# A change to a kernel

A Trainium2 kernel in Tile for eight cores. Each change is traced through the code before it is run; then its result is given, and at the end why.

## The inputs

From the reference program:

~~~python
D_MODEL = 1024
BATCH = 1
SEQ = 128
DEPTH = 2
DEC_BATCH = 1
DEC_SEQ = 1024
PAST_LEN = 256
GRID_W = 64
N_MIXERS = 2
N_HYENA = (DEPTH + 1) // 2
N_MLA = DEPTH // 2
EPS = 1e-6
HY_WIDTH = D_MODEL
SHORT_CONV = 3
FILTER_BANDS = 16
FILTER_EMB = 1 + 2 * FILTER_BANDS
FILTER_HIDDEN = 64
FAST_DECAY_PCT = 0.3
SLOW_DECAY_PCT = 1.5
DECAY_TARGET = 1e-2
N_HEADS = 16
Q_LORA = 384
KV_LORA = 256
QK_NOPE = 64
QK_ROPE = 32
V_HEAD = 64
ROPE_THETA = 10000.0
Q_BLOCK = 128
MLA_IN = Q_LORA + KV_LORA + QK_ROPE + N_HEADS * V_HEAD
kernel_name = 'hybrid_hyena_mla_diffusion_step'
_drawn_inputs = setup_float32
def setup_float32(seed: int = 0) -> dict:
    key = jax.random.key(0)
    ks = iter(jax.random.split(key, 40))
    f32 = jnp.float32
    def nrm(shape, s=1.0):
        return jax.random.normal(next(ks), shape, f32) * s
    D = D_MODEL
    return {
        'x_prompt': nrm((BATCH, SEQ, D)),
        'x_sample': nrm((DEC_BATCH, DEC_SEQ, D)),
        'cache_ckv': nrm((DEC_BATCH, N_MLA, PAST_LEN, KV_LORA)),
        'cache_kpe': nrm((DEC_BATCH, N_MLA, PAST_LEN, QK_ROPE)),
        'c': nrm((DEC_BATCH, D)),
        'c_ctx': nrm((D,)),
        'norm_w': 1.0 + nrm((DEPTH, D), 0.02),
        'ada_w': nrm((DEPTH, D, 3 * D), 0.5 * D ** -0.5),
        'ada_b': nrm((DEPTH, 3 * D), 0.02),
        'hy_w_in': nrm((N_HYENA, D, 4 * HY_WIDTH), D ** -0.5),
        'hy_conv_w': nrm((N_HYENA, SHORT_CONV, 3 * HY_WIDTH), 0.5),
        'hy_conv_b': nrm((N_HYENA, 3 * HY_WIDTH), 0.02),
        'hy_f_w1': nrm((N_HYENA, FILTER_EMB, FILTER_HIDDEN), FILTER_EMB ** -0.5),
        'hy_f_b1': nrm((N_HYENA, FILTER_HIDDEN), 0.02),
        'hy_f_freq': 1.0 + nrm((N_HYENA, FILTER_HIDDEN), 0.1),
        'hy_f_w2': nrm((N_HYENA, FILTER_HIDDEN, FILTER_HIDDEN), FILTER_HIDDEN ** -0.5),
        'hy_f_b2': nrm((N_HYENA, FILTER_HIDDEN), 0.02),
        'hy_f_w3': nrm((N_HYENA, FILTER_HIDDEN, 2 * HY_WIDTH), FILTER_HIDDEN ** -0.5),
        'hy_f_bias': nrm((N_HYENA, HY_WIDTH), 0.1),
        'hy_w_out': nrm((N_HYENA, HY_WIDTH, D), HY_WIDTH ** -0.5),
        'mla_w_in': nrm((N_MLA, D, MLA_IN), D ** -0.5),
        'mla_q_norm': 1.0 + nrm((N_MLA, Q_LORA), 0.02),
        'mla_w_qb': nrm((N_MLA, Q_LORA, N_HEADS * (QK_NOPE + QK_ROPE)), Q_LORA ** -0.5),
        'mla_kv_norm': 1.0 + nrm((N_MLA, KV_LORA), 0.02),
        'mla_w_kvb': nrm((N_MLA, KV_LORA, N_HEADS * (QK_NOPE + V_HEAD)), KV_LORA ** -0.5),
        'mla_w_o': nrm((N_MLA, N_HEADS * V_HEAD, D), (N_HEADS * V_HEAD) ** -0.5),
        'final_norm': 1.0 + nrm((D,), 0.02),
    }
def setup_float32(seed=0):
    import zlib
    import numpy as np
    out = dict(_drawn_inputs(seed))
    spreads = {}
    factors = {'cache_ckv': 8.0,
     'cache_kpe': 8.0,
     'norm_w': 2.977,
     'hy_conv_b': 8.0,
     'hy_f_b1': 8.0,
     'hy_f_freq': 8.0,
     'hy_f_b2': 8.0,
     'hy_f_bias': 3.347,
     'mla_q_norm': 8.0,
     'mla_kv_norm': 7.321,
     'final_norm': 7.588}
    for name, (base, spread) in spreads.items():
        noise = np.random.default_rng([zlib.crc32(name.encode()), seed]).standard_normal(out[name].shape)
        drawn = base * np.exp(spread * noise) if base else spread * noise
        out[name] = __import__('jax').numpy.asarray(drawn.astype(out[name].dtype))
    for name, factor in factors.items():
        out[name] = (out[name] * factor).astype(out[name].dtype)
    return out
def setup_inputs():
    return {k: jnp.asarray(v).astype(jnp.bfloat16) for k, v in setup_float32(0).items()}
~~~

## The kernel

This version passes the check below. Parts that the changes do not touch are left out, as marked.

~~~python
import math
import ml_dtypes
import numpy as np
import concourse.bass as bass
from concourse import mybir
from concourse.kernels.custom_comms.operand import get_peer_info
from concourse.libnrt import PhysicalAddress, logical_to_physical_core_id
from concourse.kernels.custom_comms.mesh import tile_mesh_allgather_device, tile_mesh_alltoall_device
AF = mybir.ActivationFunctionType
ALU = mybir.AluOpType
AX = mybir.AxisListType
BF = mybir.dt.bfloat16
H = mybir.dt.float16
F32 = mybir.dt.float32
G8 = [list(range(8))]
EPS = 1e-6
bf16 = ml_dtypes.bfloat16
def input_shard_spec():
    m = ("core_a", "core_b", "hbm")
    return {
        "ada_w": (None, None, m),
        "ada_b": (None, m),
        "hy_f_bias": (None, m),
        "mla_w_qb": (None, None, m),
        "mla_w_kvb": (None, None, m),
    }
def _consts():
# ... lines 28 to 33 left out
    TF = np.stack([np.cos(ang(t, ke)), np.sin(ang(t, kse)), np.cos(ang(t, ko)), np.sin(ang(t, ko))])
    wce = np.where(m == 0, 1.0, 2.0) / 2048.0
    wo = np.full(512, 2.0 / 2048.0)
    TI = np.stack([(TF[0] * wce).T, (TF[1] * wce).T, (TF[2] * wo).T, (TF[3] * wo).T])
    an2 = lambda k: np.pi * np.outer(t, k) / 1024.0
    TH = np.stack([np.cos(an2(ke)), np.sin(an2(ke)), np.cos(an2(ko)), np.sin(an2(ko))])
# ... lines 40 to 46 left out
    P = np.stack(
# ... lines 48 to 62 left out
    P = np.concatenate([P, ex[None]])
# ... lines 64 to 66 left out
    def feats(L):
        f32 = np.float32
        tt = np.linspace(0.0, 1.0, L, dtype=f32)[:, None]
        w = (f32(2.0 * math.pi / L) * np.arange(L, dtype=f32))[:, None]
        bands = np.linspace(1e-4, 15, 16, dtype=f32)[None, :]
        z = np.concatenate([tt, np.cos(bands * w), -np.sin(bands * w)], axis=-1).astype(np.float32)
        return z.T
# ... lines 74 to 99 left out
def kernel(tc, ins, outs):
    nc = tc.nc
    V, S, T, P = nc.vector, nc.scalar, nc.tensor, nc.gpsimd
    C = {k: nc.inline_tensor(v, name="cst" + k) for k, v in _consts().items()}
    pid = nc.partition_id()
    c128 = bass.ds(pid * 128, 128)
    c16 = bass.ds(pid * 16, 16)
    c64a = bass.ds(pid * 64, 64)
    c64b = bass.ds(pid * 64 + 512, 64)
    with tc.sbuf_pool(name="main", bufs=1) as sb:
        def tl(shape, dt, name):
            return sb.tile(shape, dt, name=name)
        s1cm = tc.sbuf_pool(name="ph1", bufs=1)
        s1 = s1cm.__enter__()
        adaw = [s1.tile([128, 8, 384], BF, name="adaw%d" % l) for l in range(2)]
        small = tl([38, 128], BF, "small")
        small2 = tl([17, 128], BF, "small2")
        IB = tl([128, 2, 128], BF, "IB")
        PT = tl([128, 9, 128], H, "PT")
        IH = tl([128, 128], H, "IH")
        win = s1.tile([128, 8, 4, 128], BF, name="win")
        zf = s1.tile([99, 1152], BF, name="zf")
        fw1 = s1.tile([99, 64], BF, name="fw1")
        fw2 = s1.tile([64, 64], BF, name="fw2")
        fw3 = s1.tile([64, 2, 128], BF, name="fw3")
        fv3 = s1.tile([3, 64], BF, name="fv3")
        fb = s1.tile([1, 128], BF, name="fb")
        dec = s1.tile([128, 1152], H, name="dec")
        xoA = s1.tile([80, 1024], BF, name="xoA", tag="xoA")
        xoB = s1.tile([64, 1024], BF, name="xoB", tag="xoB")
# ... lines 130 to 135 left out
        wmi = sb.tile([128, 8, 672], BF, name="wmi", tag="wmi")
        def late_loads():
            for t_ in range(2):
                nc.sync.dma_start(
                    out=coT[64 + 32 * t_ : 96 + 32 * t_], in_=C["CO"][bass.ds(pid, 1), :, t_, :].rearrange("a p t -> (a p) t")
                )
            nc.sync.dma_start(out=wqb[:], in_=ins["mla_w_qb"][0].rearrange("(k p) n -> p k n", p=128))
            nc.sync.dma_start(out=wkv[:], in_=ins["mla_w_kvb"][0].rearrange("(k p) n -> p k n", p=128))
            nc.sync.dma_start(out=cck[:], in_=ins["cache_ckv"][0, 0].rearrange("(a p) d -> p a d", p=128))
            nc.sync.dma_start(out=ckp[:], in_=ins["cache_kpe"][0, 0].rearrange("(a p) d -> p a d", p=128))
        def tab(nm):
            t_ = s1.tile([128, 4, 4, 512], H, name=nm, tag="tab", bufs=2)
            nc.sync.dma_start(out=t_[:], in_=C[nm][:])
            return t_
        E = mybir.EngineType
        man = tc.manual_schedule(engines={E.PE, E.Activation, E.DVE, E.Pool, E.SP})
        man.__enter__()
        nc.sync.dma_start(out=small[0:8, :], in_=ins["c"][0].rearrange("(k p) -> k p", p=128))
        nc.scalar.dma_start(out=IB[:], in_=C["IB"][:])
        nc.sync.dma_start(out=small[8:16, :], in_=ins["c_ctx"][:].rearrange("(k p) -> k p", p=128))
        nc.scalar.dma_start(out=xoA[0:16, :], in_=ins["x_prompt"][0][c16, :])
        nc.sync.dma_start(out=xoA[16:80, :], in_=ins["x_sample"][0][c64a, :])
        nc.scalar.dma_start(out=small[16:22, :], in_=ins["ada_b"][:, :].rearrange("l (k p) -> (l k) p", p=128))
        nc.sync.dma_start(out=adaw[0][:], in_=ins["ada_w"][0].rearrange("(k p) n -> p k n", p=128))
        nc.scalar.dma_start(out=small[22:38, :], in_=ins["norm_w"][:, :].rearrange("l (k p) -> (l k) p", p=128))
        nc.scalar.dma_start(out=IH[:], in_=C["IH"][:])
        nc.sync.dma_start(out=zf[:], in_=C["ZF"][:])
        for j in range(3):
            nc.sync.dma_start(out=fw1[33 * j : 33 * j + 33, :], in_=ins["hy_f_w1"][0])
        nc.scalar.dma_start(out=fv3[0:1, :], in_=ins["hy_f_b1"][:, :])
        nc.scalar.dma_start(out=fv3[1:2, :], in_=ins["hy_f_freq"][:, :])
        nc.scalar.dma_start(out=fv3[2:3, :], in_=ins["hy_f_b2"][:, :])
        nc.scalar.dma_start(out=fw2[:], in_=ins["hy_f_w2"][0])
        nc.sync.dma_start(out=xoB[:], in_=ins["x_sample"][0][c64b, :])
        wsrc = ins["hy_w_in"][0].rearrange("(k p) (b c) -> p k b c", p=128, b=4)
        nc.sync.dma_start(out=win[:, :, 2, :], in_=wsrc[:, :, 2, c128])
        nc.sync.dma_start(out=dec[:], in_=C["DC"][bass.ds(pid, 1)].rearrange("a p t -> (a p) t"))
        identb, ones = IB[:, 0, :], IB[:, 1, :]
        ident = IH[:]
        altc, sgn = PT[:, 8, 0:1], PT[0:1, 8, :]
        rows = {"c": 0, "ab": 16, "nw": 22, "qn": 38, "kn": 41, "cw0": 43, "cw1": 46, "cw2": 49, "cb": 52}
        vecs = tl([128, 55], F32, "vecs")
        vec = lambda key, j=0: vecs[:, rows[key] + j : rows[key] + j + 1]
        epsc = tl([128, 1], F32, "epsc")
        V.memset(epsc[:], EPS)
# ... lines 181 to 187 left out
        A = tl([128, 2, 2, 8], F32, "A")
        rcv = tl([128, 8, 144], H, "rcv")
        snd = tl([128, 8, 144], H, "snd")
        xoT = tl([128, 8, 144], BF, "xoT")
        big = sb.tile([128, 4, 8, 144], H, name="big", tag="big")
        with tc.psum_pool(name="ps1", bufs=8) as ps:
            def pb(shape, dt, name):
                return ps.tile(shape, dt, name=name, tag="b")
            pv = pb([128, 38], BF, "pv")
            T.transpose(pv[:], small[:], identb[0:38, 0:38])
            V.tensor_copy(out=vecs[:, 0:38], in_=pv[:])
            sc = tl([128, 8, 2], H, "sc")
            S.activation(
                sc[:].rearrange("p k c -> p c k"), vecs[:, 0:16].rearrange("p (c k) -> p c k", c=2), AF.Silu
            )
            def ada_mine(l):
                pa = pb([128, 3, 2], F32, "pa")
                for b in range(3):
                    for k in range(8):
                        T.matmul(
                            pa[:, b, :], lhsT=adaw[l][:, k, b * 128 : (b + 1) * 128], rhs=sc[:, k, :],
                            start=(k == 0), stop=(k == 7),
                        )
                am = tl([128, 3, 2], F32, "am%d" % l)
                ab = vecs[:, rows["ab"] + 3 * l : rows["ab"] + 3 * l + 3]
                V.tensor_tensor(out=am[:], in0=pa[:], in1=ab.unsqueeze(2).to_broadcast([128, 3, 2]), op=ALU.add)
                return am
            ag = [tl([128, 8, 6], F32, "ag%d" % l) for l in range(2)]
            def ada_gather(l, am):
                tile_mesh_allgather_device(
                    tc, ag[l][:], am[:].rearrange("p b c -> p (b c)"), "R p f -> S p R f", replica_groups=G8
                )
            def ada_mods(l):
                agv = ag[l][:].rearrange("p r (b c) -> p r b c", b=3)
                for cnd in range(2):
                    V.tensor_copy(
                        out=mods[:, l, cnd, :].rearrange("p (r b) -> p r b", b=3), in_=agv[:, :, :, cnd]
                    )
                    V.scalar_tensor_tensor(
                        out=A[:, l, cnd, :], in0=mods[:, l, cnd, 8:16], scalar=1.0,
                        in1=vecs[:, rows["nw"] + 8 * l : rows["nw"] + 8 * l + 8], op0=ALU.add, op1=ALU.mult,
                    )
            zc = [(0, 512), (512, 512), (1024, 128)]
            ss = tl([128, 4], F32, "ss")
            rr = tl([128, 2], F32, "rr")
            hm = [s1.tile([128, 8, w], H, name="hm%d" % w) for w in (80, 64)]
            hg = [s1.tile([128, 8, 8, w], H, name="hg%d" % w, tag="hg%d" % w) for w in (80, 64)]
            fv = tl([64, 8], F32, "fv")
            M = 12582912.0
            hd = s1.tile([64, 1152], F32, name="hd", tag="fA")
            nn = s1.tile([64, 1152], F32, name="nn", tag="fB")
            hq = s1.tile([64, 2, 1152], H, name="hq", tag="fC")
            h2 = s1.tile([64, 1152], H, name="h2")
            hh = s1.tile([128, 2, 1156], H, name="hh")
            hp = s1.tile([128, 2, 2, 512], H, name="hp")
            nrm = tl([128, 6], F32, "nrm")
            own = ((xoA, 80), (xoB, 64))
            def sq(i):
                src, n_ = own[i]
                jk = s1.tile([128, 1024], BF, name="jk", bufs=1)
                S.activation(
                    jk[0:n_, 0:512], src[:, 0:512], AF.Square, scale=1.0 / 32, accum_out=ss[0:n_, 2 * i : 2 * i + 1]
                )
                jv = s1.tile([80, 512], BF, name="jv", tag="jv")
                V.scalar_tensor_tensor(
                    out=jv[0:n_], in0=src[:, 512:1024], scalar=1.0 / 1024, in1=src[:, 512:1024], op0=ALU.mult,
                    op1=ALU.mult, accum_out=ss[0:n_, 2 * i + 1 : 2 * i + 2],
                )
                P.tensor_scalar(
                    rr[0:n_, i : i + 1], ss[0:n_, 2 * i : 2 * i + 1], ss[0:n_, 2 * i + 1 : 2 * i + 2], EPS,
                    op0=ALU.add, op1=ALU.add,
                )
                P.tensor_tensor(out=rr[0:n_, i : i + 1], in0=rr[0:n_, i : i + 1], in1=mhalf[0:n_], op=ALU.pow)
            def nt(i):
                src, n_ = own[i]
                xh = s1.tile([80, 1024], H, name="xh", tag="xh", bufs=2)
                V.tensor_scalar(xh[0:n_], src[:], rr[0:n_, i : i + 1], None, op0=ALU.mult)
                px = pb([128, 8, 80], H, "px")
                for k in range(8):
                    T.transpose(px[:, k, 0:n_], xh[0:n_, k * 128 : (k + 1) * 128], ident[0:n_, 0:n_])
                V.tensor_copy(out=hm[i][:], in_=px[:, :, 0:n_])
            def xo(i):
                src, n_ = own[i]
                px = pb([128, 8, 80], BF, "px")
                for k in range(8):
                    T.transpose(px[:, k, 0:n_], src[:, k * 128 : (k + 1) * 128], identb[0:n_, 0:n_])
                S.copy(out=xoT[:, :, 80 * i : 80 * i + n_], in_=px[:, :, 0:n_])
            pf = {}
            def L1mm(i):
                o, w = zc[i]
                pf[i] = pb([64, 512], F32, "pf")
                T.matmul(pf[i][:, 0:w], lhsT=fw1[:], rhs=zf[:, o : o + w], start=True, stop=True)
            def L2mm(i):
                o, w = zc[i]
                pf[i] = pb([64, 512], F32, "pf")
                T.matmul(pf[i][:, 0:w], lhsT=fw2[:], rhs=hq[:, 0, o : o + w], start=True, stop=False)
                T.matmul(pf[i][:, 0:w], lhsT=fw2[:], rhs=hq[:, 1, o : o + w], start=False, stop=True)
            def La(i, b):
                o, w = zc[i]
                S.activation(hd[:, o : o + w], pf[i][:, 0:w], AF.Identity, scale=fv[:, 3:4], bias=fv[:, b : b + 1])
            def Lv(i):
                o, w = zc[i]
                V.tensor_scalar(nn[:, o : o + w], hd[:, o : o + w], M, -M, op0=ALU.add, op1=ALU.add)
                V.tensor_tensor(out=hd[:, o : o + w], in0=hd[:, o : o + w], in1=nn[:, o : o + w], op=ALU.subtract)
            def L1s(i):
                o, w = zc[i]
                S.activation(nn[:, o : o + w], hd[:, o : o + w], AF.Sin, scale=6.283185)
                S.activation(hq[:, 0, o : o + w], hd[:, o : o + w], AF.Sin, scale=6.283185)
                V.tensor_tensor(
                    out=hq[:, 1, o : o + w], in0=nn[:, o : o + w], in1=hq[:, 0, o : o + w], op=ALU.subtract
                )
            def L2s(i):
                o, w = zc[i]
                S.activation(h2[:, o : o + w], hd[:, o : o + w], AF.Sin, scale=6.283185)
            def hhmm(h, i):
                o, w = zc[i]
                pf["h", h, i] = pb([128, 512], F32, "pf")
                T.matmul(pf["h", h, i][:, 0:w], lhsT=fw3[:, h, :], rhs=h2[:, o : o + w], start=True, stop=True)
            def hhv(h, i):
                o, w = zc[i]
                oo = o if o < 1024 else 1028
                V.tensor_tensor(out=hh[:, h, oo : oo + w], in0=pf["h", h, i][:, 0:w], in1=dec[:, o : o + w], op=ALU.mult)
            def habs(h):
                jk = s1.tile([128, 1024], BF, name="jk", bufs=1)
                S.activation(jk[:], hh[:, h, 0:1024], AF.Abs, accum_out=nrm[:, h : h + 1])
                jk = s1.tile([128, 1024], BF, name="jk", bufs=1)
                S.activation(jk[:, 0:128], hh[:, h, 1028:1156], AF.Abs, accum_out=nrm[:, 2 + h : 3 + h])
            def hfold(h):
                for j, op in enumerate((ALU.add, ALU.subtract)):
                    V.tensor_tensor(out=hp[:, j, h, :], in0=hh[:, h, 0:512], in1=hh[:, h, 1024:512:-1], op=op)
            f3 = lambda t_: t_[:].rearrange("p r k t -> p r (k t)")
            f2 = lambda t_: t_[:].rearrange("p k t -> p (k t)")
            cccm = tc.collective(replica_groups=G8, shared_outs=[ag[0][:], f3(hg[0]), f3(hg[1])], sems=3)
            cc = cccm.__enter__()
            sq(0), sq(1)
            nt(0)
            am0 = ada_mine(0)
            nt(1)
            pat = "R p f -> S p R f"
            na = cc.remote_dma_broadcast_einops(
                ag[0][:], am0[:].rearrange("p b c -> p (b c)"), remote_sem=cc.sems[0], repeat=pat
            )
            n0 = cc.remote_dma_broadcast_einops(f3(hg[0]), f2(hm[0]), remote_sem=cc.sems[1], repeat=pat)
            n1 = cc.remote_dma_broadcast_einops(f3(hg[1]), f2(hm[1]), remote_sem=cc.sems[2], repeat=pat)
            V.tensor_copy(out=win[0:1, 0, 1, 0:1], in_=hm[1][0:1, 0, 0:1])
            nc.sync.dma_start(out=win[:, :, 1, :], in_=wsrc[:, :, 1, c128])
            nc.sync.dma_start(out=fw3[:], in_=ins["hy_f_w3"][0].rearrange("j (h c) -> j h c", h=2)[:, :, c128])
            nc.sync.dma_start(out=fb[:], in_=ins["hy_f_bias"][:, :])
# ... lines 336 to 343 left out
            for b in (3, 0):
                nc.sync.dma_start(out=win[:, :, b, :], in_=wsrc[:, :, b, c128])
            TH = tab("TH")
            nc.sync.dma_start(out=PT[:], in_=C["PT"][:])
            nc.sync.dma_start(out=adaw[1][:], in_=ins["ada_w"][1].rearrange("(k p) n -> p k n", p=128))
            TF = tab("TF")
# ... lines 350 to 352 left out
            wins = s1.tile([128, 8, 4, 128], H, name="wins")
            def mkwins(sl):
                for k in range(8):
                    V.tensor_scalar(wins[:, k, sl, :], win[:, k, sl, :], A[:, 0, 0, k : k + 1], None, op0=ALU.mult)
            bias = tl([128, 4], F32, "bias")
            def mkbias(bs):
                pbi = pb([128, 2], F32, "pbi")
                for i, b in enumerate(bs):
                    for k in range(8):
                        T.matmul(
                            pbi[:, i : i + 1], lhsT=win[:, k, b, :], rhs=shb[:, k : k + 1], start=(k == 0), stop=(k == 7)
                        )
                for i, b in enumerate(bs):
                    V.tensor_copy(out=bias[:, b : b + 1], in_=pbi[:, i : i + 1])
            u = s1.tile([128, 3, 1156], H, name="u")
            for c0, c1 in ((0, 1), (1025, 1027), (1155, 1156)):
                P.memset(u[:, :, c0:c1], 0.0)
            def pmm(b, i):
                o, w = zc[i]
                pf[b, i] = pb([128, 512], F32, "pf")
                for k in range(8):
                    r_ = hP[:, k, :] if i == 2 else hg[0][:, :, k, 16:80] if i == 0 else hg[1][:, :, k, :]
                    T.matmul(
                        pf[b, i][:, 0:w], lhsT=(wins if o < 1024 else win)[:, k, b, :], rhs=r_,
                        start=(k == 0), stop=(k == 7),
                    )
            def pev(b, i):
                o, w = zc[i]
                kw = dict(bias=bias[:, b : b + 1]) if o < 1024 else {}
                if b == 3:
                    oo = o if o < 1024 else 1026
                    S.activation(sgt[:, oo : oo + w], pf[b, i][:, 0:w], AF.Silu, **kw)
                else:
                    d = u[:, b, (1 + o if o < 1024 else 1027) :][:, 0:w]
                    S.activation(d, pf[b, i][:, 0:w], AF.Identity, **kw)
            def conv(b, out, m):
                S.activation(out, u[:, b, 1:1155], AF.Identity, scale=vec("cw1", b), bias=vec("cb", b))
                for j in (0, 2):
                    V.scalar_tensor_tensor(
                        out=out, in0=u[:, b, j : j + 1154], scalar=vec("cw%d" % j, b), in1=out, op0=ALU.mult, op1=ALU.add
                    )
                if m is not None:
                    V.tensor_tensor(out=m, in0=m, in1=out, op=ALU.mult)
            pfv = pb([64, 4], BF, "pfv")
            T.transpose(pfv[:, 0:3], fv3[:], identb[0:3, 0:3])
            V.tensor_copy(out=fv[:, 0:3], in_=pfv[:, 0:3])
            V.tensor_scalar(fv[:, 3:4], fv[:, 1:2], 1.0 / (2 * math.pi), None, op0=ALU.mult)
            V.tensor_tensor(out=fv[:, 4:5], in0=fv[:, 0:1], in1=fv[:, 3:4], op=ALU.mult)
            V.tensor_tensor(out=fv[:, 5:6], in0=fv[:, 2:3], in1=fv[:, 3:4], op=ALU.mult)
            L1mm(0), L1mm(1), L1mm(2)
            La(0, 4), La(1, 4), La(2, 4), Lv(0), L1s(0), Lv(1), L1s(1), Lv(2), L1s(2)
            xo(0), xo(1)
            cc.wait_inc(cc.sems[0], na, acquire=[ag[0][:]])
            cc.wait_inc(cc.sems[1], n0, acquire=[f3(hg[0])])
            cc.wait_inc(cc.sems[2], n1, acquire=[f3(hg[1])])
            cccm.__exit__(None, None, None)
            hP = s1.tile([128, 8, 128], H, name="hP", tag="xoA")
            L2mm(0), L2mm(1), L2mm(2)
            ada_mods(0)
            V.tensor_copy(out=shb[:], in_=mods[:, 0, 0, 0:8])
            mkwins(slice(2, 3)), mkbias((2,))
            La(0, 5), La(1, 5), La(2, 5), Lv(0), L2s(0), Lv(1), L2s(1), Lv(2), L2s(2)
            for k in range(8):
                P.tensor_scalar(
                    hP[:, k, :].rearrange("p (r t) -> p r t", r=8), hg[0][:, :, k, 0:16], A[:, 0, 1, k : k + 1],
                    mods[:, 0, 1, k : k + 1], op0=ALU.mult, op1=ALU.add,
                )
            for b in (3, 0):
                for k in range(8):
                    P.tensor_scalar(wins[:, k, b, :], win[:, k, b, :], A[:, 0, 0, k : k + 1], None, op0=ALU.mult)
            UC = s1.tile([128, 4496], H, name="UC")
            cvv = UC[:, 0:1154]
            z = UC[:, 1156:2310]
            sgt = UC[:, 2312:3466]
            uv = UC[:, 3468:4492].rearrange("p (a t) -> p a t", a=2)
            P.memset(sgt[:, 1024:1026], 0.0)
            pmm(2, 0), pev(2, 0), pmm(2, 1), pev(2, 1)
            hhmm(0, 0), hhmm(0, 1), hhmm(0, 2), mkwins(slice(1, 2)), mkbias((1,))
            hhv(0, 0), hhv(0, 1), hhv(0, 2), habs(0), hfold(0)
            pmm(1, 0), pev(1, 0)
            pv2 = pb([128, 17], BF, "pv")
            T.transpose(pv2[:], small2[:], identb[0:17, 0:17])
            V.tensor_copy(out=vecs[:, 38:55], in_=pv2[:])
            hhmm(1, 0), hhmm(1, 1), hhmm(1, 2)
            pmm(1, 1), hhv(1, 0), hhv(1, 1), hhv(1, 2), pev(1, 1), habs(1), hfold(1)
            V.reciprocal(nrm[:, 0:4], nrm[:, 0:4])
            V.tensor_scalar(nrm[:, 0:4], nrm[:, 0:4], 16.0, None, op0=ALU.mult)
            V.tensor_scalar(nrm[:, 4:6], nrm[:, 1:4:2], -1.0, None, op0=ALU.mult)
            dg = s1.tile([128, 6, 128], H, name="dg")
            for i in range(6):
                V.tensor_scalar(dg[:, i, :], ident, nrm[:, i : i + 1], None, op0=ALU.mult)
            pmm(2, 2), pev(2, 2), pmm(1, 2), pev(1, 2), mkbias((3, 0))
            conv(2, z, None)
            pmm(3, 0), pev(3, 0), pmm(3, 1), pev(3, 1), pmm(3, 2), pev(3, 2)
            conv(1, cvv, z)
            for a in range(2):
                V.tensor_tensor(
                    out=uv[:, a, :], in0=z[:, 0:512], in1=z[:, 1023:511:-1], op=(ALU.add, ALU.subtract)[a]
                )
            pmm(0, 0), pev(0, 0), pmm(0, 1), pev(0, 1), pmm(0, 2), pev(0, 2)
            am1 = ada_mine(1)
            TI = [s1.tile([128, 2, 4, 512], H, name="TI%d" % i, tag="hg%d" % w) for i, w in enumerate((80, 64))]
# ... lines 455 to 458 left out
            ffT = s1.tile([128, 4, 4, 128], H, name="ffT")
            for i in range(4):
                p = pb([128, 4, 128], F32, "pf")
                for j in range(4):
                    cs_ = slice(j * 128, (j + 1) * 128)
                    T.matmul(p[:, j, :], lhsT=hp[:, i % 2, 0, cs_], rhs=dg[:, 0, :], start=True, stop=False)
                    if i < 2 and j == 0:
                        T.matmul(p[:, j, :], lhsT=e0[:], rhs=fb[:], start=False, stop=False)
                    T.matmul(
                        p[:, j, :], lhsT=hp[:, i % 2, 1, cs_], rhs=dg[:, 1 if i < 2 else 4, :], start=False, stop=True
                    )
                S.copy(out=ffT[:, i], in_=p[:])
            fpT = s1.tile([128, 2, 128], H, name="fpT")
            p = pb([128, 2, 128], F32, "pf")
            e512 = s1.tile([1, 2, 128], H, name="e512")
            pe = pb([1, 2, 128], F32, "pf")
            for i in range(2):
                T.matmul(p[:, i, :], lhsT=hh[:, 0, 1028:1156], rhs=dg[:, 2, :], start=True, stop=False)
                if i == 0:
                    T.matmul(p[:, i, :], lhsT=e0[:], rhs=fb[:], start=False, stop=False)
                T.matmul(p[:, i, :], lhsT=hh[:, 1, 1028:1156], rhs=dg[:, 3 + 2 * i, :], start=False, stop=True)
                T.matmul(pe[:, i, :], lhsT=hh[:, 0, 512:513], rhs=dg[:, 0, :], start=True, stop=False)
                T.matmul(pe[:, i, :], lhsT=hh[:, 1, 512:513], rhs=dg[:, 1 + 3 * i, :], start=False, stop=True)
            V.tensor_copy(out=fpT[:], in_=p[:])
            S.copy(out=e512[:], in_=pe[:])
            conv(0, cvv, sgt)
            HH = s1.tile([128, 2, 2, 4, 128], H, name="HH")
            HB = s1.tile([128, 2, 4, 128], H, name="HB")
            def spectrum(gs):
                for g, src, par, ri, edge in gs:
                    p = pb([128, 4, 128], F32, "pf")
                    for i in range(4):
                        for kt in range(4):
                            T.matmul(
                                p[:, i, :], lhsT=TH[:, g, kt, i * 128 : (i + 1) * 128], rhs=ffT[:, src, kt, :],
                                start=(kt == 0), stop=(kt == 3 and edge is None),
                            )
                        if edge is not None:
                            T.matmul(p[:, i, :], lhsT=sgn, rhs=e512[:, edge, :], start=False, stop=True)
                    S.copy(out=HH[:, par, ri], in_=p[:])
# ... lines 499 to 506 left out
            uvT = s1.tile([128, 2, 4, 128], H, name="uvT", tag="uvT")
# ... lines 508 to 512 left out
            zpT = s1.tile([128, 128], H, name="zpT")
# ... lines 514 to 516 left out
            Hp = s1.tile([128, 3, 128], H, name="Hp")
# ... lines 518 to 528 left out
            Zp = s1.tile([128, 2, 128], H, name="Zp")
            S.copy(out=Zp[:], in_=pz[:])
            Yp = s1.tile([128, 4, 128], H, name="Yp")
# ... lines 532 to 538 left out
            ZZ = s1.tile([128, 2, 2, 512], H, name="ZZ", tag="fA")
            YY = s1.tile([128, 2, 2, 4, 128], H, name="YY", tag="fB")
            m1 = s1.tile([128, 2, 512], H, name="m1", tag="xh", bufs=2)
            m2 = s1.tile([128, 2, 512], H, name="m2", tag="xh", bufs=2)
            def forward(g, src, par, ri):
                p = pb([128, 4, 128], F32, "pf")
                for i in range(4):
                    for kt in range(4):
                        T.matmul(
                            p[:, i, :], lhsT=TF[:, g, kt, i * 128 : (i + 1) * 128], rhs=uvT[:, src, kt, :],
                            start=(kt == 0), stop=(kt == 3),
                        )
                S.copy(out=ZZ[:, par, ri, :], in_=p[:].rearrange("p i c -> p (i c)"))
            def product(par):
                for ci, m_ in ((0, m1), (1, m2)):
                    h_ = HH[:, par] if (ci == 0 or par == 1) else HB[:]
                    V.tensor_tensor(
                        out=m_[:], in0=h_.rearrange("p r i c -> p r (i c)"),
                        in1=ZZ[:, par, ci, :].unsqueeze(1).to_broadcast([128, 2, 512]), op=ALU.mult,
                    )
                yv = YY[:, par].rearrange("p r i c -> p r (i c)")
                V.tensor_tensor(out=yv[:, 0, :], in0=m1[:, 0, :], in1=m2[:, 1, :], op=ALU.subtract)
                V.tensor_tensor(out=yv[:, 1, :], in0=m1[:, 1, :], in1=m2[:, 0, :], op=ALU.add)
# ... lines 562 to 579 left out
            Qs = s1.tile([128, 512], F32, name="Qs", tag="fC")
            last_act = S.copy(out=Qs[:], in_=pQ[:])
            yy = s1.tile([128, 2, 512], H, name="yy", tag="uvT")
# ... lines 583 to 600 left out
        def tl2(shape, dt, name):
            return late.tile(shape, dt, name=name)
        wmg = late.tile([128, 8, 1024], BF, name="wmg", tag="wmg")
        csT = late.tile([96, 2, 1024], F32, name="csT", tag="csT")
# ... lines 605 to 617 left out
        K = tl2([128, 2, 1408], H, "K")
        Q = tl2([128, 2, 1152], H, "Q")
        VV = tl2([128, 11, 4, 64], H, "VV")
# ... lines 621 to 661 left out
        BUFS = {"s": 5, "v": 2, "g": 1}
        side_tag = ["s"]
        def pb(shape, dt, name, tag="s"):
            tag = "v" if tag == "v" else side_tag[-1]
            return ps.tile(shape, dt, name=name, tag=tag, bufs=BUFS[tag])
# ... lines 667 to 670 left out
        V.tensor_copy(out=cT[:], in_=p[:])
# ... lines 672 to 674 left out
        V.tensor_copy(out=K[64:96, 0, 1024:1280], in_=p[64:96, :])
        V.tensor_copy(out=K[0:32, 1, 1024:1280], in_=p[64:96, :])
        xa = s2.tile([128, 8, 144], H, name="xa")
        sq = s2.tile([128, 8, 144], BF, name="sq")
        pss = pb([128, 144], F32, "pss", "v")
        def ssum(mp):
            for k in (2 * mp, 2 * mp + 1):
                T.matmul(pss[:], lhsT=ones, rhs=sq[:, k, :], start=(k == 0), stop=(k == 7))
        for mp in range(4):
# ... lines 684 to 693 left out
            xg = s2.tile([128, 2, 144], H, name="xg", bufs=2)
# ... lines 695 to 699 left out
        def grow(dst, o, w, h):
            p = pb([128, 4, 128], F32, "po", "s")
            for j in range(4):
                T.matmul(p[0:w, j, :], lhsT=big[:, 3, 4 * h + j, o : o + w], rhs=ident, start=True, stop=True)
            return lambda: S.copy(out=dst[:, h * 512 : (h + 1) * 512], in_=p[0:w].rearrange("p j c -> p (j c)"))
        def xrow():
            p = pb([128, 8, 128], H, "po", "s")
            for k in range(8):
                T.transpose(p[0:80, k, :], x1T[:, k, 0:80], ident)
            return lambda: S.copy(out=x1t[:], in_=p[0:80].rearrange("p k c -> p (k c)"))
        def rstd(out, p, n):
            S.activation(out, p, AF.Ln, scale=1.0 / n, bias=epsc[:])
            S.activation(out, out, AF.Exp, scale=-0.5)
        r1 = s2.tile([128, 144], F32, name="r1")
        r1b = s2.tile([128, 144], H, name="r1b")
# ... lines 715 to 718 left out
        h2h = [s2.tile([128, 4, 144], H, name="h2%d" % hf) for hf in range(2)]
# ... lines 720 to 725 left out
        gg = s2.tile([128, 8, 144], F32, name="gg")
        tg = s2.tile([128, 8, 144], F32, name="tg")
        def gate(mp):
            p = pb([128, 2, 144], F32, "po", "x")
            for i in range(2):
                m = 2 * mp + i
                mm(p[:, i, :], lambda k: wmg[:, k, m * 128 : (m + 1) * 128])
            S.copy(out=gg[:, 2 * mp : 2 * mp + 2, :], in_=p[:])
        def gate_max():
            P.tensor_scalar(tg[:], gg[:], -80.0, None, op0=ALU.max)
        def gate_fin(i):
            hv = slice(4 * (i % 2), 4 * (i % 2) + 4)
            if i < 6:
                kw = dict(bias=1.0) if i // 2 == 1 else dict(scale=-1.0)
                S.activation(tg[:, hv], tg[:, hv], AF.Ln if i // 2 == 1 else AF.Exp, **kw)
            else:
                P.tensor_tensor(out=sg2[:], in0=tg[:], in1=gg[:], op=ALU.mult)
        minek = s2.tile([128, 3, 144], H, name="minek")
        P.memset(minek[:, 2, :], 0.0)
        mineq = s2.tile([128, 3, 144], H, name="mineq")
        def mm(p, w):
            for k in range(8):
                T.matmul(p, lhsT=w(k), rhs=h2h[k // 4][:, k % 4, :], start=(k == 0), stop=(k == 7))
        if True:
            lat, rl = {}, {}
            def lat_mm(key, c0, nt, tag):
                lat[key] = pb([128, nt, 144], F32, "po", tag)
                for i in range(nt):
                    mm(lat[key][:, i, :], lambda k: wmi[:, k, c0 + i * 128 : c0 + (i + 1) * 128])
                sq_ = s2.tile([128, nt, 144], BF, name="sq" + key)
                S.activation(sq_[:], lat[key][:], AF.Square)
                return sq_
            def lat_norm(key, sq_, nt, out):
                pr = pb([128, 144], F32, "po", "v")
                for i in range(nt):
                    T.matmul(pr[:], lhsT=ones, rhs=sq_[:, i, :], start=(i == 0), stop=(i == nt - 1))
                r = s2.tile([128, 144], F32, name="r" + key)
                rstd(r[:], pr[:], 128 * nt)
                for i in range(nt):
                    V.scalar_tensor_tensor(
                        out=out[:, i, :], in0=lat[key][:, i, :], scalar=vec(key, i), in1=r[:], op0=ALU.mult, op1=ALU.mult
                    )
# ... lines 768 to 774 left out
            k1 = s2.tile([128, 144], F32, name="k1")
# ... lines 776 to 788 left out
        wog = late.tile([128, 8, 1024], H, name="wog", tag="wmg")
        def fold(*ks):
            for k in ks:
                P.tensor_tensor(out=wog[:, k, :], in0=wo[:, k, :], in1=gall[:], op=ALU.mult)
        o2 = [tl2([128, 8, w], H, "o2%d" % i) for i, (o, w) in enumerate(groups)]
        s3 = late
        stg = s3.tile([128, 3, 128], H, name="stg")
        def ksl(slot, o, w):
            if o < 1024:
                return kvg[:, o // 128 : (o + w) // 128, slot, 16:144]
            if o < 1280:
                return cT[:, slot, o - 1024 : o - 1024 + w]
            return stg[:, slot, o - 1280 : o - 1280 + w]
        def kexp(parts, tag):
            p = pb([128, 512], F32, "pt", tag)
            o0 = parts[0][0]
            w0 = sum(w for _, w in parts)
            for o, w in parts:
                for k in range(2):
                    T.matmul(
                        p[:, o - o0 : o - o0 + w], lhsT=wkn[:, k, :], rhs=ksl(k, o, w), start=(k == 0), stop=(k == 1)
                    )
            return p, o0, w0
        def kput(pk, h, eng):
            p, o0, w0 = pk
            r = slice(64 * h, 64 * h + 64)
            if eng is S:
                S.copy(out=K[r, h, o0 : o0 + w0], in_=p[r, 0:w0])
            else:
                V.tensor_copy(out=K[r, h, o0 : o0 + w0], in_=p[r, 0:w0])
        def krope(h):
            p0 = 64 - 64 * h
            E_ = P if h else V
            E_.tensor_copy(
                out=K[p0 : p0 + 32, h, 0:1024].rearrange("p (r t) -> p r t", r=8), in_=kvg[64:96, :, 2, 16:144]
            )
            E_.tensor_copy(out=K[p0 : p0 + 32, h, 1280:1408], in_=stg[64:96, 2, :])
        scale = 1.0 / math.sqrt(96.0)
        qt1 = s2.tile([96, 2, 512], H, name="qt1")
        qsl = {0: (16, 64), 512: (80, 64), 1024: (0, 16)}
        def qexp(o, w):
            c0, cw = qsl[o]
            p = pb([128, 512], F32, "pt", "x")
            for k in range(3):
                T.matmul(p[:, 0:w], lhsT=wqn[:, k, :], rhs=qg[:, :, k, c0 : c0 + cw], start=(k == 0), stop=(k == 2))
            S.activation(Q[0:64, 0, o : o + w], p[0:64, 0:w], AF.Copy, scale=-scale)
            S.activation(Q[64:128, 1, o : o + w], p[64:128, 0:w], AF.Copy, scale=-scale)
# ... lines 836 to 864 left out
        def vexp(k0):
            kts = list(range(k0, min(k0 + 4, 11)))
            p = pb([128, 4, 2, 64], F32, "pt", "s")
            for i, kt in enumerate(kts):
                for k in range(2):
                    T.matmul(
                        p[:, i], lhsT=ksl(k, kt * 128, 128), rhs=wvv[:, k, :, 64:128], start=(k == 0), stop=(k == 1)
                    )
            S.copy(out=VV[:, k0 : k0 + len(kts), 0:4:3, :], in_=p[:, 0 : len(kts)])
        mx = s3.tile([128, 3, 18], F32, name="mx")
        nm = s3.tile([128, 18], F32, name="nm")
        KQ = [(0, 96), (0, 128)]
# ... lines 877 to 881 left out
        KEYS = ((0, 512), (512, 512), (1024, 256))
        def score(i, j):
            p = ps.tile([128, 512], F32, name="sc", tag="s", bufs=5)
# ... lines 885 to 918 left out
        def turn(i):
            for g in range(2):
                p = ps.tile([128, 5, 128], H, name="pt", tag="s", bufs=5)
                for k in range(5):
                    T.transpose(p[:, k, :], eS[:, i % 3, (5 * g + k) * 128 : (5 * g + k + 1) * 128], ident)
                (V.tensor_copy if g else S.copy)(out=eT[:, i % 4, 5 * g : 5 * g + 5, :], in_=p[:])
        def norm(po, c0, h, q0, qw):
            n0, d0 = (0, 64) if h == 0 else (64, 0)
            den = s3.tile([128, 512], F32, name="den", tag="den", bufs=2)
            S.activation(den[n0 : n0 + 64, 0:qw], po[d0 : d0 + 64, c0 : c0 + qw], AF.Ln)
            S.activation(den[n0 : n0 + 64, 0:qw], den[n0 : n0 + 64, 0:qw], AF.Exp, scale=-1.0)
            late_v.append(lambda: norm_v(po, den, c0, h, q0, qw))
# ... lines 931 to 975 left out
        eS = sb.tile([128, 3, 1280], H, name="eS", tag="big")
        eT = sb.tile([128, 4, 10, 128], H, name="eT", tag="wmi")
        LAG, BYDMA = 4, 15
# ... lines 979 to 990 left out
        }
        def step(i, norm_now=True):
            score(i, 0)
            if tiles[i]:
# ... lines 995 to 1011 left out
        def flush(keep=0):
            while len(late_v) > keep:
                late_v.pop(0)()
        def states(d):
# ... lines 1016 to 1019 left out
            def fin():
                sto = s3.tile([128, 128], BF, name="sto%d" % d)
                V.tensor_copy(out=sto[:, 0:cw], in_=p[:, 0:cw])
                if slot < 2:
                    nc.sync.dma_start(out=outs[2][0, 0][:, slot * 128 : (slot + 1) * 128], in_=sto[:])
                else:
                    nc.sync.dma_start(out=outs[3][0, 0], in_=sto[:, 0:32])
# ... lines 1027 to 1029 left out
        r2 = [s3.tile([128, 8, w], H, name="r2%d" % gi) for gi, (o, w) in enumerate(groups)]
        og = [s3.tile([128, 8, w], H, name="og%d" % gi) for gi, (o, w) in enumerate(groups)]
        ya = [wout[0:80], ya1[:]]
        yb = [s3.tile([w, 1024], BF, name="y%d" % gi) for gi, (o, w) in enumerate(groups)]
        jk = s3.tile([80, 1024], BF, name="jk")
        x2 = s3.tile([80, 1024], F32, name="x2")
        sts = [s3.tile([w, 3], F32, name="sts%d" % gi) for gi, (o, w) in enumerate(groups)]
# ... lines 1037 to 1039 left out
        ) as cc:
            def send(gi):
                n = cc.remote_dma_broadcast_einops(r2[gi][:], o2[gi][:], remote_sem=cc.sems[gi], rearrange=a2a)
                cc.wait_inc(cc.sems[gi], n, acquire=[r2[gi][:]])
# ... lines 1044 to 1061 left out
            def store(*pieces):
                for arm in tc.SwitchCoreId([E.SP], n=256):
                    if arm.logical % 8 == 0:
                        for dst, own, got in pieces:
                            dv = dst.rearrange("(r p) d -> p r d", r=8)
                            nc.sync.dma_start(out=dv[:, 0], in_=own)
                        for dst, own, got in pieces:
                            dv = dst.rearrange("(r p) d -> p r d", r=8)
                            nc.sync.dma_start(out=dv[:, 1:8], in_=got[:, 1:8])
            def ogate(gi):
                o, w = groups[gi]
                V.tensor_tensor(out=og[gi][:], in0=r2[gi][:], in1=sg2[:, :, o : o + w], op=ALU.mult)
            def rms(gi, parts):
                w = groups[gi][1]
                t_ = sts[gi]
                for src, c_, a_ in parts:
                    S.activation(jk[0:w, c_], src, AF.Square, scale=1.0 / 32, accum_out=t_[:, a_ : a_ + 1])
                V.scalar_tensor_tensor(
                    out=t_[:, 0:1], in0=t_[:, 0:1], scalar=t_[:, 1:2], in1=t_[:, 2:3], op0=ALU.add, op1=ALU.add
                )
                S.activation(t_[:, 0:1], t_[:, 0:1], AF.Ln, bias=epsc[0:w])
                S.activation(t_[:, 0:1], t_[:, 0:1], AF.Exp, scale=-0.5)
            w0 = groups[0][1]
            pf0 = s3.tile([80, 1024], H, name="pf0", tag="pf")
            pw = {}
            CH = (slice(0, 512), slice(512, 768), slice(768, 1024))
            def warm(n_):
                p = pb([128, 512], F32, "pt")
                for _ in range(n_):
                    T.matmul(p[:], lhsT=ident, rhs=K[:, 1, 0:512], start=True, stop=True)
            def t0_mm(c_):
                p = pb([w0, 512], F32, "pw", "v") if c_.start < 768 else pb([w0, 512], F32, "pw")
                pw[c_.start] = p[:, 0 : c_.stop - c_.start]
                for k in range(8):
                    T.matmul(pw[c_.start], lhsT=og[0][:, k, :], rhs=wo[:, k, c_], start=(k == 0), stop=(k == 7))
            def t0_res(c_):
                V.tensor_tensor(out=x2[:, c_], in0=pw[c_.start], in1=gb[:, c_], op=ALU.mult)
                V.tensor_tensor(out=x2[:, c_], in0=x2[:, c_], in1=x1t[:, c_], op=ALU.add)
                P.tensor_tensor(out=pf0[:, c_], in0=x2[:, c_], in1=fnb[0:w0, c_], op=ALU.mult)
            def t0_norm():
                rms(0, [(x2[:, c_], c_, n_) for n_, c_ in enumerate(CH)])
                V.tensor_scalar(yb[0][:], pf0[:], sts[0][:, 0:1], None, op0=ALU.mult)
# ... lines 1104 to 1118 left out
            p1t = [ps.tile([64, 512], F32, name="p1", tag="s", bufs=5) for n_ in range(3)]
# ... lines 1120 to 1138 left out
            pf1 = s3.tile([64, 1024], H, name="pf1", tag="pf")
# ... lines 1140 to 1150 left out
~~~

## The check

Each version is built for the chip and then run in the instruction-level simulator with its race detector on. The run must end, and the outputs must be finite and agree with the reference within bounds. A version can fail by a data race, a semaphore race, a deadlock, NaN or inf, wrong values, a read of memory that it has not written, or a refusal by the build. The simulator fills memory that was never written with NaN and refuses most reads of bytes that still belong to an earlier tile. Tile gives a tile its slot at its first write; tiles of one tag take their slots in the order in which the code first writes them, while other ready work may be reordered; a deadlock over slots is found when the kernel is built.

## Change 1, to the kernel above

~~~diff
--- before.py
+++ after.py
@@ -152,23 +152,24 @@
         man.__enter__()
         nc.sync.dma_start(out=small[0:8, :], in_=ins["c"][0].rearrange("(k p) -> k p", p=128))
         nc.scalar.dma_start(out=IB[:], in_=C["IB"][:])
+        nc.gpsimd.dma_start(out=xoA[0:16, :], in_=ins["x_prompt"][0][c16, :])
         nc.sync.dma_start(out=small[8:16, :], in_=ins["c_ctx"][:].rearrange("(k p) -> k p", p=128))
-        nc.scalar.dma_start(out=xoA[0:16, :], in_=ins["x_prompt"][0][c16, :])
+        nc.scalar.dma_start(out=small[16:22, :], in_=ins["ada_b"][:, :].rearrange("l (k p) -> (l k) p", p=128))
         nc.sync.dma_start(out=xoA[16:80, :], in_=ins["x_sample"][0][c64a, :])
-        nc.scalar.dma_start(out=small[16:22, :], in_=ins["ada_b"][:, :].rearrange("l (k p) -> (l k) p", p=128))
+        nc.scalar.dma_start(out=small[22:38, :], in_=ins["norm_w"][:, :].rearrange("l (k p) -> (l k) p", p=128))
         nc.sync.dma_start(out=adaw[0][:], in_=ins["ada_w"][0].rearrange("(k p) n -> p k n", p=128))
-        nc.scalar.dma_start(out=small[22:38, :], in_=ins["norm_w"][:, :].rearrange("l (k p) -> (l k) p", p=128))
-        nc.scalar.dma_start(out=IH[:], in_=C["IH"][:])
-        nc.sync.dma_start(out=zf[:], in_=C["ZF"][:])
-        for j in range(3):
-            nc.sync.dma_start(out=fw1[33 * j : 33 * j + 33, :], in_=ins["hy_f_w1"][0])
+        nc.sync.dma_start(out=xoB[:], in_=ins["x_sample"][0][c64b, :])
+        nc.sync.dma_start(
+            out=fw1[:].rearrange("(j p) n -> j p n", j=3),
+            in_=ins["hy_f_w1"][0].unsqueeze(0).to_broadcast([3, 33, 64]),
+        )
         nc.scalar.dma_start(out=fv3[0:1, :], in_=ins["hy_f_b1"][:, :])
         nc.scalar.dma_start(out=fv3[1:2, :], in_=ins["hy_f_freq"][:, :])
         nc.scalar.dma_start(out=fv3[2:3, :], in_=ins["hy_f_b2"][:, :])
-        nc.scalar.dma_start(out=fw2[:], in_=ins["hy_f_w2"][0])
-        nc.sync.dma_start(out=xoB[:], in_=ins["x_sample"][0][c64b, :])
+        nc.sync.dma_start(out=zf[:], in_=C["ZF"][:])
         wsrc = ins["hy_w_in"][0].rearrange("(k p) (b c) -> p k b c", p=128, b=4)
         nc.sync.dma_start(out=win[:, :, 2, :], in_=wsrc[:, :, 2, c128])
+        nc.sync.dma_start(out=fw2[:], in_=ins["hy_f_w2"][0])
         nc.sync.dma_start(out=dec[:], in_=C["DC"][bass.ds(pid, 1)].rearrange("a p t -> (a p) t"))
         identb, ones = IB[:, 0, :], IB[:, 1, :]
         ident = IH[:]
@@ -195,6 +196,7 @@
                 return ps.tile(shape, dt, name=name, tag="b")
             pv = pb([128, 38], BF, "pv")
             T.transpose(pv[:], small[:], identb[0:38, 0:38])
+            V.tensor_copy(out=IH[:], in_=identb)
             V.tensor_copy(out=vecs[:, 0:38], in_=pv[:])
             sc = tl([128, 8, 2], H, "sc")
             S.activation(
@@ -271,7 +273,11 @@
                 px = pb([128, 8, 80], BF, "px")
                 for k in range(8):
                     T.transpose(px[:, k, 0:n_], src[:, k * 128 : (k + 1) * 128], identb[0:n_, 0:n_])
-                S.copy(out=xoT[:, :, 80 * i : 80 * i + n_], in_=px[:, :, 0:n_])
+                return lambda: V.tensor_copy(out=xoT[:, :, 80 * i : 80 * i + n_], in_=px[:, :, 0:n_])
+            def warm(n_):
+                p = pb([128, 512], F32, "pf")
+                for _ in range(n_):
+                    T.matmul(p[:], lhsT=win[:, 0, 2, :], rhs=win[:, 0:4, 2, :], start=True, stop=True)
             pf = {}
             def L1mm(i):
                 o, w = zc[i]
@@ -293,6 +299,8 @@
                 o, w = zc[i]
                 S.activation(nn[:, o : o + w], hd[:, o : o + w], AF.Sin, scale=6.283185)
                 S.activation(hq[:, 0, o : o + w], hd[:, o : o + w], AF.Sin, scale=6.283185)
+            def L1d(i):
+                o, w = zc[i]
                 V.tensor_tensor(
                     out=hq[:, 1, o : o + w], in0=nn[:, o : o + w], in1=hq[:, 0, o : o + w], op=ALU.subtract
                 )
@@ -319,10 +327,9 @@
             f2 = lambda t_: t_[:].rearrange("p k t -> p (k t)")
             cccm = tc.collective(replica_groups=G8, shared_outs=[ag[0][:], f3(hg[0]), f3(hg[1])], sems=3)
             cc = cccm.__enter__()
-            sq(0), sq(1)
-            nt(0)
+            sq(0), nt(0)
             am0 = ada_mine(0)
-            nt(1)
+            sq(1), nt(1)
             pat = "R p f -> S p R f"
             na = cc.remote_dma_broadcast_einops(
                 ag[0][:], am0[:].rearrange("p b c -> p (b c)"), remote_sem=cc.sems[0], repeat=pat
@@ -400,18 +407,17 @@
             V.tensor_tensor(out=fv[:, 4:5], in0=fv[:, 0:1], in1=fv[:, 3:4], op=ALU.mult)
             V.tensor_tensor(out=fv[:, 5:6], in0=fv[:, 2:3], in1=fv[:, 3:4], op=ALU.mult)
             L1mm(0), L1mm(1), L1mm(2)
-            La(0, 4), La(1, 4), La(2, 4), Lv(0), L1s(0), Lv(1), L1s(1), Lv(2), L1s(2)
-            xo(0), xo(1)
+            x0, x1 = xo(0), xo(1)
+            La(0, 4), La(1, 4), La(2, 4), Lv(0), Lv(1), L1s(0), Lv(2), x0(), L1s(1), L1d(0), L1s(2), L1d(1), x1(), L1d(2)
+            warm(5)
             cc.wait_inc(cc.sems[0], na, acquire=[ag[0][:]])
             cc.wait_inc(cc.sems[1], n0, acquire=[f3(hg[0])])
             cc.wait_inc(cc.sems[2], n1, acquire=[f3(hg[1])])
             cccm.__exit__(None, None, None)
             hP = s1.tile([128, 8, 128], H, name="hP", tag="xoA")
-            L2mm(0), L2mm(1), L2mm(2)
             ada_mods(0)
             V.tensor_copy(out=shb[:], in_=mods[:, 0, 0, 0:8])
-            mkwins(slice(2, 3)), mkbias((2,))
-            La(0, 5), La(1, 5), La(2, 5), Lv(0), L2s(0), Lv(1), L2s(1), Lv(2), L2s(2)
+            mkwins(slice(2, 3)), mkbias((2,)), warm(3)
             for k in range(8):
                 P.tensor_scalar(
                     hP[:, k, :].rearrange("p (r t) -> p r t", r=8), hg[0][:, :, k, 0:16], A[:, 0, 1, k : k + 1],
@@ -426,15 +432,17 @@
             sgt = UC[:, 2312:3466]
             uv = UC[:, 3468:4492].rearrange("p (a t) -> p a t", a=2)
             P.memset(sgt[:, 1024:1026], 0.0)
-            pmm(2, 0), pev(2, 0), pmm(2, 1), pev(2, 1)
-            hhmm(0, 0), hhmm(0, 1), hhmm(0, 2), mkwins(slice(1, 2)), mkbias((1,))
-            hhv(0, 0), hhv(0, 1), hhv(0, 2), habs(0), hfold(0)
+            pmm(2, 0)
+            L2mm(0), L2mm(1), L2mm(2)
+            La(0, 5), La(1, 5), La(2, 5), Lv(0), Lv(1), Lv(2), pev(2, 0), L2s(0), L2s(1), L2s(2)
+            pmm(2, 1), pev(2, 1), mkwins(slice(1, 2)), mkbias((1,))
             pmm(1, 0), pev(1, 0)
+            hhmm(0, 0), hhmm(0, 1), hhmm(0, 2), hhv(0, 0), hhv(0, 1), hhv(0, 2), habs(0), hfold(0)
+            hhmm(1, 0), hhmm(1, 1), hhmm(1, 2), hhv(1, 0), hhv(1, 1), hhv(1, 2)
+            pmm(1, 1), pev(1, 1), habs(1), hfold(1)
             pv2 = pb([128, 17], BF, "pv")
             T.transpose(pv2[:], small2[:], identb[0:17, 0:17])
             V.tensor_copy(out=vecs[:, 38:55], in_=pv2[:])
-            hhmm(1, 0), hhmm(1, 1), hhmm(1, 2)
-            pmm(1, 1), hhv(1, 0), hhv(1, 1), hhv(1, 2), pev(1, 1), habs(1), hfold(1)
             V.reciprocal(nrm[:, 0:4], nrm[:, 0:4])
             V.tensor_scalar(nrm[:, 0:4], nrm[:, 0:4], 16.0, None, op0=ALU.mult)
             V.tensor_scalar(nrm[:, 4:6], nrm[:, 1:4:2], -1.0, None, op0=ALU.mult)
~~~

### Trace

1. Hunks in order.
 - DMA block: the `xoA[0:16]` load moves from scalar to `nc.gpsimd`. The loads of `small[16:22]`, `small[22:38]`, `xoB`, `zf` and `fw2` move. The `IH` load is removed. Three `fw1` loads become one with a split destination.
 - `V.tensor_copy(out=IH[:], in_=identb)` is added.
 - `xo` returns a lambda that copies on Vector, and `warm` is added (PSUM tag "b").
 - `L1s` loses its subtraction to `L1d` (`hq`, `nn`).
 - `sq`, `nt` and `ada_mine` are reordered.
 - The first-layer sequence gains `x0`, `x1` and `warm(5)`. L2 moves after `pmm(2, 0)`, and `warm(3)` is added.
 - The hhmm/hhv/habs/pmm/pev/`pv2` block is reordered.

2. The gpsimd load. `xoA[0:16]` and `xoA[16:80]` are disjoint partitions, and both sides of the load are BF, so nothing casts. The Trainium skill lists direct DMAs from GpSimd as ordinary. `c16` uses `pid`, which the scalar and sync queues already consume in the same form. The first reader, `sq(0)`, follows in program order, and Tile places the wait. Nothing fails here.

3. `IH`. Removed: `nc.scalar.dma_start(out=IH[:], in_=C["IH"][:])`. Added: a copy from `IB[:, 0, :]`, which is [128,128], into [128,128] H. `identb` is the matrix used in `T.transpose(pv[:], small[:], identb[0:38, 0:38])`, so it is an identity, and 0 and 1 are exact in both dtypes. The first printed reader is `nt(0)`, later than the copy. Lines 181 to 187 are left out and nothing is claimed about them. The body of `_consts` is partly left out, but `ident` serves as a transpose identity, which fixes its meaning.

4. `fw1`. Before, each j wrote `fw1[33 * j : 33 * j + 33, :]`, with partition as the leading dim. Now the destination is `fw1[:].rearrange("(j p) n -> j p n", j=3)`. In [step, count] with a row of 64 elements it reads [33·64, 3], [64, 33], [1, 64]. The source is a zero-step broadcast [0, 3], [64, 33], [1, 64]. The shapes agree at [3, 33, 64], and repeating a source is legal. Does the middle dim address partitions?

5. Dim 0 is j, stepping 33 partitions; dim 1 is p, stepping one whole partition. The Trainium skill's DMA rules say that an SBUF-side pattern whose non-leading dim steps whole partitions builds and runs but mis-addresses. The partition comes from dim 0 only, and later steps run inside that partition's row. The stated exemption is a destination walked through a DGE shape register, and nothing printed asks for one.
 - j=0: partition 0 receives p=0 at bytes 0–127, p=1 at 128–255, p=16 at 2048–2175 and p=32 at 4096–4223.
 - j=1 and j=2: the same at partitions 33 and 66.
 - `fw1` owns 128 bytes per partition, so 4096 bytes on each of three partitions land outside the tile.
 - Partitions 1–32, 34–65 and 67–98 of `fw1` receive nothing.

6. The reader is `T.matmul(pf[i][:, 0:w], lhsT=fw1[:], rhs=zf[:, o : o + w], ...)`, which takes all 99 partitions. By step 5, 96 of them were never written and hold NaN. No other printed line writes `fw1`. With a flat partition·row+element reading, dims 0 and 1 would together cover rows 0 to 98 and the load would be right. The skill states that the chip does not read it that way.

7. PSUM tag "b", 8 slots. `pfv` is released by its copy. Three `L1mm` tiles and two `px` tiles of 1280 bytes make 5 live. `La` frees three, and `x0()` and `x1()` free two. `warm` makes one tile, written five times with `start=True`; with no reader it is released after its last matmul. Later, `pmm(2, 0)` plus three `L2mm` tiles make 4. The `hhmm` groups hold 3 before their `hhv`. The maximum stays under 8, so there is no slot cycle.

8. `warm` operands. `win[:, 0, 2, :]` is [128,128] and `win[:, 0:4, 2, :]` streams 512 columns into one 2 KiB bank. Block 2 is written by the sync load of `win[:, :, 2, :]`, earlier in program order. The later `win[0:1, 0, 1, 0:1]` write touches block 1. These operands are legal.

9. The sine split. For slice 1 the order is `Lv(1)`, `L1s(1)`, `L1d(1)`. `Lv(2)` touches columns 1024–1151 only. `L1d(i)` reads the `nn` and `hq[:, 0]` that `L1s(i)` wrote. The second `La(i, 5)` and `Lv(i)` overwrite `hd` and `nn` after those reads, and `L2mm` reads `hq` after all three `L1d` calls. The result is preserved.

10. `xo` and `hP`. The transposes read `xoA` before `hP` (tag "xoA", 2048 bytes, the same size) takes its slot. The copy reads only `px`, BF to BF, which Vector may read from PSUM.

11. The later reorder. `pev(2, 0)` follows `mkbias((2,))`. `hhmm(0, ·)` follows the three `L2s`. `pmm(1, 0)` follows `mkwins(slice(1, 2))`. Both `habs` calls precede `V.reciprocal(nrm[:, 0:4], ...)`. `pv2` still fills `vecs[:, 38:55]` before `conv(2, z, None)`. `fw2`, now on sync, precedes `L2mm`. In `sq(1)`, `jk` and `jv` each reuse the one slot of their own tag in first-write order. All of these hold.

12. Weighing. The slots, the sine split and the reordering close. The `fw1` destination does not. Under the stated addressing rule it writes outside its tile and leaves 96 partitions unwritten before the first `L1mm`, on every schedule. The forecast is therefore an access outside the tile or a read of unwritten memory. The doubt left is whether the check resolves the split partition dim flatly, in which case the version should pass.

Verdict before the run: it reads memory that it has not written, or goes out of bounds (chance of passing: 42 in 100).

### Result

The version read memory that it had not written, or went out of bounds.

~~~text
concourse.bass_interp.WorkerFailure: Worker process crashed during simulation: 1 (exit code 1), 2 (exit code 1), 4 (exit code 1), 5 (exit code 1), 6 (exit code 1), 7 (exit code 1), 8 (exit code 1)
Worker 1 raised ValueError: fw1_116: access pattern [[2112, 3], [1, 2112]] at element offset 0, with 2-byte elements, spans bytes [0, 4224) of each partition, counted from the tensor's first byte there, but the tensor's bytes there are [0, 128). On trn2 a run past the end does not wrap into the next partition: it lands on whatever is allocated after the tensor in the same one. Keep the access inside the tensor, or allocate one tensor that covers the whole range
(The other workers' errors are in this exception's `raised`, and on stderr.)
~~~

## Trying a fix

Steps 4 to 6 of the trace found this fault. The message's `[[2112, 3], [1, 2112]]` is their split destination of `fw1`: 33·64 = 2112 elements run inside one partition, bytes [0, 4224) against the tile's [0, 128). A repair has to give each third its own leading partition range.

~~~diff
--- before.py
+++ after.py
@@ -160,8 +160,6 @@
         nc.sync.dma_start(out=adaw[0][:], in_=ins["ada_w"][0].rearrange("(k p) n -> p k n", p=128))
         nc.sync.dma_start(out=xoB[:], in_=ins["x_sample"][0][c64b, :])
-        nc.sync.dma_start(
-            out=fw1[:].rearrange("(j p) n -> j p n", j=3),
-            in_=ins["hy_f_w1"][0].unsqueeze(0).to_broadcast([3, 33, 64]),
-        )
+        for j in range(3):
+            nc.sync.dma_start(out=fw1[33 * j : 33 * j + 33, :], in_=ins["hy_f_w1"][0])
         nc.scalar.dma_start(out=fv3[0:1, :], in_=ins["hy_f_b1"][:, :])
         nc.scalar.dma_start(out=fv3[1:2, :], in_=ins["hy_f_freq"][:, :])
~~~

Three loads put 33 partitions each at 0, 33 and 66, so all 99 rows of `fw1` are written inside their 128 bytes before `L1mm`. They are the loads of the passing version and bring no new tile. The remaining risk is a second fault hidden by the crash: the moved L2 block, the two `xo` copies or `warm` on the shared tag "b". The trace's steps 7 to 11 find those in order, so a pass is likely. Chance of passing: 85 in 100.

The patched version passed the check.

The run confirms that with three loads, each with its 33 partitions in dim 0, the whole kernel passes; it was not run on a chip. The patch cures the fault. It gives up the merging of three `fw1` loads into one, and keeps their new place after `xoB` and the rest of the change. The same three slices could also be issued from another queue. The moved loads, `warm` and the reordering passed together; no run tested one alone.

## Why change 1 failed

The deciding rule is in the Trainium skill's DMA page: the partition of an SBUF operand comes from dim 0 alone, and later steps run on inside that partition. Before the change, each load's slice `fw1[33 * j : 33 * j + 33, :]` kept the partitions in dim 0. The data would be misplaced on a chip too: the skill reports such patterns measured on trn2 as landing in unrelated SBUF bytes. This kernel was not run on a chip.

The trace in hindsight. The forecast was right, and step 5 decided it. Step 6's NaN read of 96 partitions is a sound consequence, but the run never reached it, since the access itself was refused. The message settles the doubt left open in step 12: the check does not resolve the split dim flatly. The patched version keeps the moved loads, `warm` and the reordering that steps 2 and 7 to 11 closed, and they held together in that run.

To carry over. When the SBUF side of a DMA gets a new access pattern, as when partition-sliced loads are merged through a `rearrange`, check that every partition step sits in dim 0. A later dim that steps whole rows runs past the tensor inside one partition. The one exemption is a destination walked through a DGE shape register, which may step partitions in later dims.
